# A change to a kernel

A Trainium2 kernel in raw Bass. Each change is traced through the code before it is run; then its result is given, and at the end why.

## The inputs

From the reference program:

~~~python
D_MODEL = 2048
BATCH = 1
SEQ = 256
DEPTH = 2
N_A_LAYERS = max(DEPTH // 2, 1)
N_B_LAYERS = DEPTH - N_A_LAYERS
SSM_EXPAND = 2
D_INNER = SSM_EXPAND * D_MODEL
SSM_HEAD_DIM = 64
SSM_HEADS = D_INNER // SSM_HEAD_DIM
SSM_GROUPS = 8
D_STATE = 128
D_CONV = 4
CHUNK = 128
GN = SSM_GROUPS * D_STATE
CONV_DIM = D_INNER + 2 * GN
D_IN_PROJ = D_INNER + CONV_DIM + SSM_HEADS
ATT_HEAD_DIM = 64
ATT_HEADS = D_MODEL // ATT_HEAD_DIM
KV_HEADS = 4
Q_PER_KV = ATT_HEADS // KV_HEADS
Q_WIDTH = ATT_HEADS * ATT_HEAD_DIM
KV_WIDTH = KV_HEADS * ATT_HEAD_DIM
WINDOW = 128
ROT_DIM = ATT_HEAD_DIM // 4
ROPE_THETA = 500000.0
ALPHA = (2.0 * DEPTH) ** 0.25
BETA = (8.0 * DEPTH) ** -0.25
EPS = 1e-5
DEPTH_2 = 1
N_MIXERS = 2
GRID_W = 64
NA_HEADS = 16
NA_HEAD_DIM = D_MODEL // NA_HEADS
WIN_H = 8
WIN_W = 16
ML_PROJ_FACTOR = 2
ML_INNER = ML_PROJ_FACTOR * D_MODEL
ML_HEADS = 4
ML_HEAD_DIM = ML_INNER // ML_HEADS
ML_QKV_BLOCK = 4
ML_CONV_K = 4
ML_CHUNK = 64
MLP_HIDDEN = 4 * D_MODEL
def setup_inputs(seed=0):
    out = dict(first_inputs(seed))
    for name, value in second_inputs(seed + 1).items():
        if name != "x":
            out[name + "_2"] = value
    return out
def setup_inputs(seed=0):
    import zlib
    import numpy as np
    out = dict(_drawn_inputs(seed))
    spreads = {}
    factors = {'a_conv_b': 5.252,
     'a_norm_w': 7.383,
     'kv_b': 8.0,
     'b_q_bias': 8.0,
     'b_sinks': 8.0,
     'norm_mix_2': 7.775,
     'norm_mlp_2': 9.415,
     'na_q_gain_2': 8.0,
     'na_k_gain_2': 8.0,
     'na_rel_bias_2': 2.903}
    for name, (base, spread) in spreads.items():
        noise = np.random.default_rng([zlib.crc32(name.encode()), seed]).standard_normal(out[name].shape)
        drawn = base * np.exp(spread * noise) if base else spread * noise
        out[name] = __import__('jax').numpy.asarray(drawn.astype(out[name].dtype))
    for name, factor in factors.items():
        out[name] = (out[name] * factor).astype(out[name].dtype)
    return out
~~~

## The kernel

This version passes the check below. Parts that the changes do not touch are left out, as marked.

~~~python
from contextlib import ExitStack
import numpy as np
import concourse.bass as bass
from concourse import mybir
F32 = mybir.dt.float32
F32R = mybir.dt.float32r
I32 = mybir.dt.int32
ALU = mybir.AluOpType
ACT = mybir.ActivationFunctionType
AX_X = mybir.AxisListType.X
P = 128
T = 256
TT = T // P
D = 2048
KT = D // P
PANEL = 512
NB = PANEL // P
RING = 4
UPP = KT // 2
# ... lines 20 to 25 left out
GROUPS = 8
# ... lines 27 to 29 left out
XS_TILES = INNER // P
B_TILE0, C_TILE0 = XS_TILES, XS_TILES + GROUPS
BC_PANELS = 2 * GROUPS * P // PANEL
# ... lines 33 to 48 left out
GW = 64
# ... lines 50 to 56 left out
NV_UNITS = D // PANEL * UPP
NSLOTS = NV_UNITS + UPP
TURN_Q, TURN_K = 3, 5
NH_LATE = 3 * NH // 4
KEPT_AT = {NV_UNITS - 1: (0, 1), NV_UNITS: (2, 3), NV_UNITS + 1: (4, 5)}
VALUES_AT = [UPP * (h // 4 + 1) + 2 * (h % 4) + 1 if h < NH_LATE else NV_UNITS + 1 + h - NH_LATE for h in range(NH)]
# ... lines 63 to 89 left out
def program(nc, xT, x, pos, conv_w, conv_b, dt_bias, a_log, d_skip, norm_w, w_in, w_out, kv_w, kv_b, b_in,
# ... lines 91 to 93 left out
    with es:
# ... lines 95 to 100 left out
        def place(name, shape, dt=F32, at=None):
            size = 4 * int(np.prod(shape[1:]))
            size = (size + 31) // 32 * 32
            if at is None:
                at = cursor[0]
                cursor[0] += size
            assert at + size <= 229344, (name, at, size)
            return nc.alloc_sbuf_tensor_at(name, list(shape), dt, offset=at)
# ... lines 109 to 146 left out
        zs = place("zs", [P, NB, T])
# ... lines 148 to 152 left out
        yl = place("yl", [P, XS_TILES, T], F32R, at=R)
        yh_at = cursor[0]
        yh = place("yh", [P, XS_TILES, T], F32R)
        xin = place("xin", [P, KT, T], at=yh_at)
        maskf = place("maskf", [P, 6 * P], at=yh_at + 4 * KT * T)
        self_ = place("self", [16, HPG], at=yh_at + 4 * KT * T + 24 * P)
# ... lines 159 to 164 left out
        xsg = place("xsg", [P, NB, T])
# ... lines 166 to 176 left out
        wdt = place("wdt", [P, KT, SSM_HEADS], at=a0)
        wdr = place("wdr", [P, KT, 2 * SSM_HEADS], F32R, at=a0 + 4096)
        dv = {}
        for n, name in enumerate(["dlo", "v", "nab", "dt", "da", "cum", "one"]):
            dv[name] = place("dt_" + name, [SSM_HEADS, T], at=yh_at + 1024 * n)
        cumh = place("cumh", [SSM_HEADS, T], F32R, at=yh_at + 7168)
        cuml = place("cuml", [SSM_HEADS, T], F32R, at=yh_at + 8192)
        ang = [place(f"ang{n}", [P, 2, TT, HALF], at=yh_at + 16384 + 4096 + 128 * n) for n in range(6)]
# ... lines 185 to 221 left out
        nP = place("nP", [P, 2, TT, T], at=R + 16384)
        nPT = place("nPT", [P, 2, TT, T], at=R + 16384 + 4096)
        oraw = [place(f"oraw{n}", [P, 2, T], at=R + 16384 + 8192 + 2048 * n if n < 4 else nsq_at + 2048 * (n - 4))
                for n in range(NH_LATE // 2)]
        junk = place("junk", [P, TT, D], at=R + 32768)
# ... lines 227 to 229 left out
        rl = place("rl", [P, 2, NB, T])
        sq = place("sq", [P, NB, T])
# ... lines 232 to 256 left out
        def feature_unit(pe, u, dyn, c, bank, ah, al):
            pe.wait_ge(S("lo_ready"), u + 1 + dyn * 8)
            for t in range(2):
                k = 2 * c + t
                for n in range(NB):
# ... lines 262 to 292 left out
        def _(sp):
# ... lines 294 to 299 left out
            with sp.Fori(1, BC_PANELS) as i:
                for c in range(UPP):
                    load_unit(sp, UPP + c, i - 1, v[c][:, :, bass.ds(i * PANEL + 2 * INNER, PANEL)])
            with sp.Fori(0, GROUPS) as i:
                for c in range(UPP):
                    load_unit(sp, UPP * BC_PANELS + c, i, v[c][:, :, bass.ds(i * PANEL + INNER, PANEL)])
            with sp.Fori(0, GROUPS) as i:
# ... lines 307 to 309 left out
            with sp.Fori(0, D // PANEL) as i:
# ... lines 311 to 315 left out
            def stream(first, n, w, col0=0):
                v = rows2(w)
                with sp.Fori(0, n) as i:
# ... lines 319 to 325 left out
            with sp.Fori(0, QUARTERS) as q:
                with sp.Fori(0, 4) as i:
                    for c in range(UPP):
                        load_unit(sp, MLP + c, q * 8 + i, v1[c][:, :, bass.ds(q * D + i * PANEL, PANEL)])
                with sp.Fori(0, 4) as i:
# ... lines 331 to 339 left out
        def _(pool):
# ... lines 341 to 388 left out
            def fetch(i):
                pool.wait_ge(S("silu_done"), BC_PANELS + 1 + i)
                wait(pool, "xt_ready", i)
                pool.tensor_copy(bg[:], tile(xbc, i + B_TILE0))
                pool.tensor_copy(xsg[:].rearrange("p a b -> p (a b)"), tile(xbc, i * NB, NB)).then_inc(S("group_in"), 1)
# ... lines 394 to 403 left out
            with pool.Fori(0, GROUPS - 2) as i:
# ... lines 405 to 445 left out
            pool.wait_ge(S("ln1_in"), 32)
            pool.wait_ge(S("x_ready"), 3 * UPP)
            v = g.done(pool.tensor_tensor(xtok[:, 0, :], xtok[:, 0, :], lnrow[:, 0, :], ALU.mult))
            g.wait(pool, v)
            pool.tensor_tensor(xtok[:, 0, :], xtok[:, 0, :], lnrow[:, 1, :], ALU.add).then_inc(S("x2_ready"), 1)
            rms_rstd(0)
            pool.wait_ge(S("x2_ready"), 1)
            pool.wait_ge(S("x2_ready_1"), 1)
            pool.wait_ge(S("pad_out"), 16)
            for r_ in range(ROWS):
                for i in range(ROWS):
                    at = (r_ % 2) * GW
                    src = bass.AP(bias_dram.tensor, (i - r_ + ROWS - 1) * NH * GW * PADW + GW - 1,
                                  [[PADW - 1, GW], [GW * PADW, NH], [1, GW]])
                    pool.dma_start(bias[at:at + GW, :, r_ // 2, i * GW:(i + 1) * GW], src).then_inc(S("bias_in"), 16)
            pool.wait_ge(S("bias_in"), 16 * ROWS * ROWS)
            for at in (0, GW):
                v = bias[at:at + GW].rearrange("p h t (i c) -> p (h t i) c", c=GW)
                n = NH * TT * ROWS
                lo = v[:, :, 0:GW - WW]
                a = g.done(pool.affine_select(out=lo, in_=lo, compare_op=ALU.is_ge, fill=NEG, base=WW // 2,
                                              pattern=[[0, n], [1, GW - WW]], channel_multiplier=-1))
                g.wait(pool, a)
                hi = v[:, :, WW:]
                g.done(pool.affine_select(out=hi, in_=hi, compare_op=ALU.is_ge, fill=NEG, base=WW // 2 - 1 - WW,
                                          pattern=[[0, n], [-1, GW - WW]], channel_multiplier=1))
            g.wait(pool, g.n)
            pool.sem_inc(S("bias_ready"), 1)
            for n in range(2):
                pool.wait_ge(S("nss_ready"), n + 1)
                v = g.done(pool.tensor_scalar(nvar[:, n], nss[:, n], 1.0 / ND, RMS_EPS, ALU.mult, ALU.add))
                g.wait(pool, v)
                pool.tensor_tensor(nrs[:, n], nvar[:, n], nhalf[:, 0:TT * NH].rearrange("p (a b) -> p a b", a=TT),
                                   ALU.pow).then_inc(S("nrs_ready"), 1)
            rms_rstd(1)
        @block.scalar
        def _(act):
            a = Steps(S("act_step"))
            small = ((cw[:], conv_w), (cb[:], conv_b), (nw[:], norm_w), (d2[:], d_skip), (dtb[:], dt_bias),
                     (alog[:], a_log), (gcol[:], ln_gc), (bcol[:], ln_bc), (rcol[:], gains),
                     (qg[:], q_gain), (kg[:], k_gain), (posi[:], pos),
                     (snk[:], sinks.rearrange("(a n) -> a n", a=1).to_broadcast([P, AH])),
                     (wdt[:], w_in[:, INNER + CONV_DIM:INNER + CONV_DIM + SSM_HEADS].rearrange(
                         "(k p) n -> p k n", p=P)))
            def load_small(some):
                for dst, src in some:
                    act.dma_start(dst, src).then_inc(S("small_in"), 16)
            load_small(small[:3])
            for c in range(4):
                act.wait_ge(S(f"x_in{c}"), 16)
                act.activation(xh[:, 4 * c:4 * c + 4, :], xin[:, 4 * c:4 * c + 4, :], ACT.Copy).then_inc(S("xh_ready"), 1)
                split_hi(act, c, 0)
            load_small(small[3:])
            for c in range(RING):
                split_hi(act, RING + c, 0)
            act.wait_ge(S("const_ready"), 1)
            act.wait_ge(S("ident_ready"), 1)
            act.activation(identr[:], ident[:], ACT.Copy)
            act.activation(mask[:], maskf[:], ACT.Copy)
            act.activation(sel[:], self_[:], ACT.Copy).then_inc(S("constr_ready"), 1)
            act.wait_ge(S("small_in"), 16 * SMALL)
            act.activation(wdr[:, :, 0:SSM_HEADS], wdt[:], ACT.Copy).then_inc(S("wdh_ready"), 1)
            for c in range(RING, UPP):
                split_hi(act, RING + c, 0)
            n = CONV_DIM // PANEL
            def silu(i, t):
                act.wait_ge(S("conv_done"), i + 1)
                v = tile(xbc, t, NB)
                act.activation(v, v, ACT.Silu).then_inc(S("silu_done"), 1)
            def silu_panel(i, t):
                for c in range(UPP):
                    split_hi(act, RING + UPP + c, i - 1)
                    if c == RING - 1:
                        silu(i - 1, t)
            silu_panel(1, B_TILE0)
            act.wait_ge(S("dt_mm"), 1)
            act.activation(dv["dlo"][:], ps[SSM_HEADS:P, 4, 0:T], ACT.Copy).then_inc(S("dlo_ready"), 1)
            act.activation(aexp[:], alog[:], ACT.Exp)
            act.wait_ge(S("nab_ready"), 1)
            s = a.done(act.activation(dv["nab"][:], dv["nab"][:], ACT.Exp))
            a.wait(act, s)
            act.activation(dv["nab"][:], dv["nab"][:], ACT.Ln, bias=ones[0:SSM_HEADS]).then_inc(S("ln_ready"), 1)
            act.wait_ge(S("cum_ready"), 1)
            act.activation(cumh[:], dv["cum"][:], ACT.Copy).then_inc(S("cumh_ready"), 1)
            with act.Fori(2, BC_PANELS + 1) as i:
                silu_panel(i, i * NB + (B_TILE0 - NB))
            act.wait_ge(S("ang_ready"), 1)
            act.wait_ge(S("halfpi_ready"), 1)
            act.activation(cs[:, 1], ang[3][:, 1], ACT.Sin)
            act.activation(cs[:, 0], ang[4][:, 1], ACT.Sin, scale=-1.0, bias=halfpi[:]).then_inc(S("cs_ready"), 1)
            with act.Fori(BC_PANELS + 1, n) as i:
                silu_panel(i, (i - (BC_PANELS + 1)) * NB)
            silu(n - 1, XS_TILES - NB)
            act.wait_ge(S("ncum_ready"), 1)
            def head(g, j):
                h = g * HPG + j
                act.wait_ge(S("diff_ready"), h + 1)
                wait(act, "m_ready", h - 1)
                o, b = Dm[:, j % 2], 4 + j % 2
                act.activation(o[:, 0:T], ps[:, b, 0:T], ACT.Exp, bias=cols(ncum[:, 0, :], h, 1))
                act.activation(o[:, T:], ps[:, b, T:3 * P], ACT.Exp,
                               bias=cols(ncum[:, 1, :], h, 1)).then_inc(S("exp_done"), 1)
            def output_hi(g):
                act.wait_ge(S("y3_ready"), g + 1)
                act.activation(tile(yh, g * NB, NB), tile(xbc, g * NB, NB), ACT.Copy).then_inc(S("yh_ready"), 1)
            def group(g, prev):
                for j in range(HPG):
                    head(g, j)
                    split_hi(act, Z + RING + j, g)
                    if prev is not None and j == 5:
                        output_hi(prev)
                act.wait_ge(S("unit_done"), Z + UPP + g * UPP)
                wait(act, "ms_done", g)
                act.activation(zs[:, 0:2, :].rearrange("p a b -> p (a b)"), ps[:, 0, :], ACT.Silu)
                act.activation(zs[:, 2:4, :].rearrange("p a b -> p (a b)"), ps[:, 1, :], ACT.Silu)\
                   .then_inc(S("acc_free0"), 1)
                act.wait_ge(S("y2_ready"), g + 1)
                act.activation(zs[:].rearrange("p a b -> p (a b)"), tile(xbc, g * NB, NB), ACT.Square)\
                   .then_inc(S("sq_ready"), 1)
            group(0, None)
            with act.Fori(1, GROUPS) as g:
                group(g, g - 1)
            for c in range(2 * UPP):
                split_hi(act, OUT + RING + c, 0)
                if c == LAST_SPREAD + 1:
                    output_hi(GROUPS - 1)
            with act.Fori(1, D // PANEL) as i:
                for c in range(2 * UPP):
                    split_hi(act, OUT + RING + c, i * 2)
            def scaled(prod, gain, shift):
                for kp in range(UPP):
                    act.wait_ge(S("xt_mm"), UPP * prod + kp + 1)
                    wait(act, "x_ready", UPP * prod + kp - 1 if kp > 1 or prod else 0)
                    for n in range(2):
                        k = 2 * kp + n
                        last = act.activation(xtmp[:, kp % 2, n, :], ps[:, 4 + kp % 4, n * T:(n + 1) * T], ACT.Identity,
                                              bias=shift[:, k:k + 1], scale=gain[:, k:k + 1])
                    last.then_inc(S("xtmp_ready"), 1)
            scaled(0, gcol[:, 0, :], bcol[:, 0, :])
            def splits(first, n, panel=None):
                with act.Fori(0, n) as i:
                    for c in range(UPP):
                        split_hi(act, first + RING + c, i)
                    if panel:
                        panel(i)
            def turned(prod, scale=None):
                for kp in range(UPP):
                    act.wait_ge(S("xt_mm"), UPP * (prod if prod < 3 else prod - 1) + kp + 1)
                    if scale is None:
                        last = act.activation(tile(xh, 2 * kp, 2), ps[:, 4 + kp % 4, :], ACT.Copy)
                    else:
                        for n in range(2):
                            k = 2 * kp + n
                            last = act.activation(xh[:, k, :], ps[:, 4 + kp % 4, n * T:(n + 1) * T], ACT.Copy,
                                                  scale=rcol[:, scale, k:k + 1])
# ... lines 601 to 645 left out
                last.then_inc(S("ssq_ready"), 1)
            act.wait_ge(S("g2_ready"), 2)
            scaled(2, g2col, b2col)
            def rows_pair(dst, col0, u0, l0):
                def body(i, before=None):
                    for s_ in range(2):
                        for c in range(UPP):
                            split_hi(act, u0 + RING + s_ * UPP + c, i * 2)
                        if before and s_ == 0:
                            before()
                        act.wait_ge(S("unit_done"), u0 + (s_ + 1) * UPP + i * (2 * UPP))
                        par = (l0 + s_) % 2
                        for m in range(TT):
                            at = i * (2 * PANEL) + (s_ * PANEL + col0)
                            v = dst[:, m, at:at + PANEL] if isinstance(at, int) else dst[:, m, bass.ds(at, PANEL)]
                            last = act.activation(v, ps[:, 2 * par + m, :], ACT.Copy, scale=rx[:, m:m + 1])
                        last.then_inc(S(f"acc_free{par}"), 1)
                return body
            def x2_squares():
                squares(0)
                act.wait_ge(S("rx_ready"), 1)
            body = rows_pair(nqt, 0, NQ, L_NQ)
            body(0, x2_squares)
            body(1)
            body = rows_pair(nkt, 0, NK, L_NK)
            with act.Fori(0, 2) as i:
                body(i)
            def heads_turned(dst, gain, first):
                for n in range(NH // 2):
                    act.wait_ge(S("nt_mm"), first + n + 1)
                    act.activation(tile(dst, 2 * n, 2), ps[:, 4 + n % 4, :], ACT.Copy, scale=gain[:])\
                       .then_inc(S("nt_turned"), 1)
            def v_rows(n):
                par = (L_NV + n) % 2
                act.wait_ge(S("unit_done"), NV + (n + 1) * UPP)
                for m in range(TT):
                    last = act.activation(nqt[:, m, n * PANEL:(n + 1) * PANEL], ps[:, 2 * par + m, :], ACT.Copy,
                                          scale=rx[:, m:m + 1])
                last.then_inc(S(f"acc_free{par}"), 1)
            def n_exp(h):
                act.wait_ge(S("nmax_ready"), h + 1)
                wait(act, "npt_mm", h - 1)
                wait(act, "nrec_ready", h - 1)
                for m in range(TT):
                    last = act.activation(nP[:, h % 2, m, :], nsb[:, h % 2, m, :], ACT.Exp, bias=nmax[:, h % 2, m:m + 1],
                                          accum_out=nsum[:, h % 2, m:m + 1])
                last.then_inc(S("nsum_ready"), 1)
            def n_weights(h):
                act.wait_ge(S("npt_mm"), h + 1)
                wait(act, "no_mm", h - 1)
                act.activation(nPT[:, h % 2].rearrange("p a b -> p (a b)"), ps[:, 6, :], ACT.Copy)\
                   .then_inc(S("npt_ready"), 1)
            def n_out(h):
                act.wait_ge(S("no_mm"), h + 1)
                src = ps[:, 7, (h % 2) * T:(h % 2 + 1) * T]
                if h < NH_LATE:
                    act.activation(oraw[h // 2][:, h % 2, :], src, ACT.Copy).then_inc(S("no_read"), 1)
                else:
                    act.activation(xh[:, h, :], src, ACT.Copy).then_inc(S("no_hi"), 1)
            def kept_hi(n):
                act.wait_ge(S("no_read"), 2 * n + 2)
                act.activation(tile(xh, 2 * n, 2), oraw[n][:].rearrange("p a b -> p (a b)"), ACT.Copy)\
                   .then_inc(S("no_hi"), 1)
            for j in range(NSLOTS):
                if j % UPP == 0 and 0 < j <= NV_UNITS:
                    v_rows(j // UPP - 1)
# ... lines 712 to 718 stand in the diff
                    heads_turned(nqT, qg, 0)
                if j == TURN_K:
                    heads_turned(nkT, kg, NH // 2)
                for h, v in enumerate(VALUES_AT):
                    if j == v - 1:
                        n_weights(h)
                for h, v in enumerate(VALUES_AT):
                    if j == v - 3:
                        n_exp(h)
# ... lines 728 to 733 stand in the diff
            def hidden_panel(q, i, s_):
                for c in range(UPP):
                    split_hi(act, MLP + RING + s_ * UPP + c, q * 8 + i * 2)
                act.wait_ge(S("unit_done"), MLP + (s_ + 1) * UPP + q * (8 * UPP) + i * (2 * UPP))
                par = (L_MLP + s_) % 2
                n = q * 4 + i * 2 + s_
                act.wait_ge(S("a_ready"), n + (-1 + 2))
                v = rl[:, s_]
                act.activation(v[:, 0:2, :].rearrange("p a b -> p (a b)"), ps[:, 2 * par, :], ACT.Relu)
                act.activation(v[:, 2:4, :].rearrange("p a b -> p (a b)"), ps[:, 2 * par + 1, :], ACT.Relu)\
                   .then_inc(S("relu_done"), 1)
                act.wait_ge(S("relu_done"), n + 1)
                act.sem_inc(S(f"acc_free{par}"), 1)
                act.activation(tile(ah, i * (2 * NB) + s_ * NB, NB), v.rearrange("p a b -> p (a b)"), ACT.Square)\
                   .then_inc(S("ah_ready"), 1)
            def down_splits(u0, dyn, n):
                for c in range(n):
                    split_hi(act, u0 + RING + c, dyn)
            def quarter(q, lastq):
                with act.Fori(0, 2) as i:
                    for s_ in range(2):
                        hidden_panel(q, i, s_)
                if not lastq:
                    with act.Fori(0, 4) as i:
                        down_splits(MLP + 4 * UPP, q * 8 + i, UPP)
                else:
                    with act.Fori(0, 3) as i:
                        down_splits(MLP + 4 * UPP, i + q * 8, UPP)
                    down_splits(MLP + 4 * UPP, q * 8 + 3, UPP - RING)
            with act.Fori(0, QUARTERS - 1) as q:
                quarter(q, False)
            quarter(QUARTERS - 1, True)
        @block.tensor
        def _(pe):
            def acc_free(par, k):
                pe.wait_ge(S(f"acc_free{par}"), k + 1)
            acc_free(0, 0)
            for c in range(UPP):
                pe.wait_ge(S("xl_ready"), c // 2 + 1)
                feature_unit(pe, XBC + c, 0, c, 0, xh, xl)
            pe.wait_ge(S("const_ready"), 1)
            pe.wait_ge(S("small_in"), 16 * SMALL)
            pe.matmul(ps[:, 7, 0:XS_TILES], e2[:], d2[:], start=True, stop=True).then_inc(S("dcol_mm"), 1)
            pe.wait_ge(S("wdl_ready"), 1)
            for n, a_ in enumerate((xh, xl)):
                for k in range(KT):
                    last = pe.matmul(ps[:, 4, 0:T], wdr[:, k, :], a_[:, k, :], start=(n == 0 and k == 0),
                                     stop=(n == 1 and k == KT - 1))
            last.then_inc(S("dt_mm"), 1)
            acc_free(1, 0)
            for c in range(UPP):
                feature_unit(pe, XBC + UPP + c, 0, c, 2, xh, xl)
            with pe.Fori(1, CONV_DIM // PANEL // 2) as i:
                for par in range(2):
                    acc_free(par, i)
                    for c in range(UPP):
                        feature_unit(pe, XBC + UPP * par + c, i * 2, c, 2 * par, xh, xl)
            def from_q1(t, n):
                return t[:, n, P:T] if isinstance(n, int) else \
                    t[:, bass.ds(n, 1), P:T].rearrange("p a b -> p (a b)")
            def group_start(g):
                pe.wait_ge(S("group_in"), g + 1)
                wait(pe, "cb_read", g)
                pe.matmul(ps[:, 2, 0:T], bg[:, 0:P], tile(xbc, g + C_TILE0), start=True, stop=True,
                          skip_group_check=True)
                pe.matmul(ps[:, 2, T:3 * P], bg[:, P:T], from_q1(xbc, g + C_TILE0), start=False, stop=True,
# ... lines 800 to 802 left out
                for c in range(2):
                    for n in range(NB):
# ... lines 805 to 869 left out
            with pe.Fori(1, GROUPS) as g:
# ... lines 871 to 882 left out
            with pe.Fori(1, D // PANEL // 2) as i:
# ... lines 884 to 897 left out
            def token_panels(first, l0, n, prod):
# ... lines 899 to 909 left out
                else:
                    with pe.Fori(0, n // 2) as i:
# ... lines 912 to 1014 left out
            for j in range(NSLOTS):
# ... lines 1016 to 1019 left out
                if j >= NV_UNITS:
# ... lines 1021 to 1041 left out
            with pe.Fori(0, QUARTERS) as q:
                with pe.Fori(0, 2) as i:
# ... lines 1044 to 1049 left out
                with pe.Fori(0, 2) as i:
# ... lines 1051 to 1057 left out
        def _(dve):
            d = Steps(S("dve_step"))
            dve.sem_inc(S("acc_free0"), 1)
            dve.sem_inc(S("acc_free1"), 1)
            for c in range(4):
                dve.wait_ge(S("xh_ready"), c + 1)
                dve.tensor_tensor(xl[:, 4 * c:4 * c + 4, :], xin[:, 4 * c:4 * c + 4, :],
                                  xh[:, 4 * c:4 * c + 4, :].bitcast(F32), ALU.subtract).then_inc(S("xl_ready"), 1)
                split_lo(dve, c, 0)
            for c in range(RING):
                split_lo(dve, RING + c, 0)
            dve.wait_ge(S("wdh_ready"), 1)
            dve.tensor_tensor(wdr[:, :, SSM_HEADS:], wdt[:], wdr[:, :, 0:SSM_HEADS].bitcast(F32),
                              ALU.subtract).then_inc(S("wdl_ready"), 1)
            for c in range(RING, UPP):
                split_lo(dve, RING + c, 0)
            dve.wait_ge(S("dcol_mm"), 1)
            dve.tensor_copy(dcol[:], ps[:, 7, 0:XS_TILES])
            dve.wait_ge(S("xl_ready"), 4)
            one = d.done(dve.memset(dv["one"][:], 1.0))
            def conv(i, par, t0):
                st = [None] * NB
                for k in range(KCONV):
                    for n in range(NB):
                        t = t0 + n
                        src = ps[:, 2 * par + n // 2, (n % 2) * T:(n % 2 + 1) * T]
                        wk = cw[:, bass.ds(t, 1), KCONV - 1 - k:KCONV - k].rearrange("p a b -> p (a b)")
                        if k == 0:
                            ins = dve.tensor_scalar(tile(xbc, t), src, wk, cb[:, bass.ds(t, 1)], ALU.mult, ALU.add)
                        else:
                            d.wait(dve, st[n])
                            v = xbc[:, bass.ds(t, 1), k:T].rearrange("p a b -> p (a b)")
                            ins = dve.scalar_tensor_tensor(v, src[:, 0:T - k], wk, v, ALU.mult, ALU.add)
                        if k < KCONV - 1:
                            st[n] = d.done(ins)
                ins.then_inc(S("conv_done"), 1)
                dve.wait_ge(S("conv_done"), i + 1)
                dve.sem_inc(S(f"acc_free{par}"), 1)
            pairs = CONV_DIM // PANEL // 2
            def conv_pairs(first, n, tile0):
                with dve.Fori(0, n) as i:
                    d.enter(i, 2 * NB * (KCONV - 1))
                    for par in range(2):
                        conv_panel(2 * first + par, i * 2, par, i * (2 * NB) + (tile0 + par * NB), True)
                    d.leave(n)
            def conv_panel(n, dyn, par, t0, more):
                dve.wait_ge(S("unit_done"), XBC + UPP * (n + 1) + dyn * UPP)
                conv(dyn + n, par, t0)
                if more:
                    for c in range(UPP):
                        split_lo(dve, RING + UPP * (n + 1) + c, dyn)
            conv_panel(0, 0, 0, B_TILE0, True)
            dve.wait_ge(S("dlo_ready"), 1)
            s = d.done(dve.scalar_tensor_tensor(dv["v"][:], ps[0:SSM_HEADS, 4, 0:T], dtb[:], dv["dlo"][:],
                                                ALU.add, ALU.add))
            d.wait(dve, s)
            dve.scalar_tensor_tensor(dv["nab"][:], dv["v"][:], -1.0, dv["v"][:], ALU.mult, ALU.min)\
               .then_inc(S("nab_ready"), 1)
            dve.wait_ge(S("ln_ready"), 1)
            dve.scalar_tensor_tensor(dv["dt"][:], dv["v"][:], 0.0, dv["nab"][:], ALU.max, ALU.add)\
               .then_inc(S("dt_ready"), 1)
            dve.wait_ge(S("dt_ready"), 1)
            s = d.done(dve.tensor_scalar(dv["da"][:], dv["dt"][:], aexp[:], -1.0, ALU.mult, ALU.mult))
            d.wait(dve, s)
            dve.tensor_tensor_scan(dv["cum"][:], dv["one"][:], dv["da"][:], 0.0, ALU.mult, ALU.add)\
               .then_inc(S("cum_ready"), 1)
# ... lines 1124 to 1130 stand in the diff
            pf = ang[0][:, 0, :, 0]
            dve.wait_ge(S("small_in"), 16 * SMALL)
            s = d.done(dve.tensor_copy(pf, posi[:]))
            d.wait(dve, s)
            th, kk, rr, r1, r2 = ang[1][:, 0], ang[1][:, 1], ang[2][:, 0], ang[2][:, 1], ang[3][:, 1]
            for n in range(HALF):
                f = float(np.float32(ROPE_THETA) ** np.float32(-2.0 * n / ROT))
                s = d.done(dve.tensor_scalar(th[:, :, n], pf, f, None, ALU.mult))
            d.wait(dve, s)
            s = d.done(dve.tensor_scalar(kk, th, 1.0 / (2 * np.pi), 1.5 * 2 ** 23, ALU.mult, ALU.add))
            d.wait(dve, s)
            s = d.done(dve.tensor_scalar(kk, kk, 1.5 * 2 ** 23, None, ALU.subtract))
            d.wait(dve, s)
            c1 = 6.28125
            c2 = float(np.float32(np.round((2 * np.pi - c1) * 2 ** 21) / 2 ** 21))
            c3 = 2 * np.pi - c1 - c2
            for src, c_, dst in ((th, c1, rr), (rr, c2, r1), (r1, c3, r2)):
                s = d.done(dve.scalar_tensor_tensor(dst, kk, -c_, src, ALU.mult, ALU.add))
                d.wait(dve, s)
            dve.scalar_tensor_tensor(ang[4][:, 1], r2, -1.0, r2, ALU.mult, ALU.max).then_inc(S("ang_ready"), 1)
            conv_pairs(BC_PANELS // 2, GROUPS // 2 - 1, 0)
            for par in range(2):
                n = BC_PANELS + GROUPS - 2 + par
                conv_panel(n, 0, par, XS_TILES + (par - 2) * NB, par == 0)
            dve.wait_ge(S("dtt_mm"), 1)
            dve.tensor_copy(dtt[:].rearrange("p a b -> p (a b)"), ps[:, 5, 0:2 * SSM_HEADS])
            dve.tensor_scalar(ncum[:].rearrange("p a b -> p (a b)"), ps[:, 5, 2 * SSM_HEADS:4 * SSM_HEADS], -1.0,
                              None, ALU.mult).then_inc(S("ncum_ready"), 1)
            dve.wait_ge(S("ncum_ready"), 1)
            def y_read(g, t):
                p_ = g * (HPG // 2) + t
                dve.wait_ge(S("y_done"), p_ * 2 + 2)
                v = tile(xbc, g * NB + t)
                dve.scalar_tensor_tensor(v, v, cols(dcol, g * NB + t, 1), ps[:, (3, 6)[t % 2], 0:T],
                                         ALU.mult, ALU.add).then_inc(S("y_read"), 1)
            def mean_square(g):
                dve.wait_ge(S("ms_done"), g + 1)
                wait(dve, "rs_ready", g)
                dve.tensor_scalar(ms2[:], ps[:, 7, 0:TT], 1.0 / PANEL, LN_EPS, ALU.mult, ALU.add)\
                   .then_inc(S("ms_read"), 1)
            def normed(g):
                dve.wait_ge(S("rb_ready"), g + 1)
                dve.wait_ge(S("y2_ready"), g + 1)
                for n in range(NB):
                    v = tile(xbc, g * NB + n)
                    last = dve.scalar_tensor_tensor(v, v, cols(nw, g * NB + n, 1), ps[:, 7, 0:T], ALU.mult, ALU.mult)
                last.then_inc(S("y3_ready"), 1)
            def output_lo(g):
                dve.wait_ge(S("yh_ready"), g + 1)
                dve.tensor_tensor(tile(yl, g * NB, NB), tile(xbc, g * NB, NB), tile(yh, g * NB, NB).bitcast(F32),
                                  ALU.subtract).then_inc(S("yl_ready"), 1)
            def group(g, prev):
                dve.wait_ge(S("cb_ready"), g + 1)
                wait(dve, "m_ready", g * HPG)
                dve.tensor_copy(CBs[:], ps[:, 2, 0:3 * P]).then_inc(S("cb_read"), 1)
                dve.wait_ge(S("xt_ready"), g + 1)
                wait(dve, "y_done", g * HPG)
                for c in range(2):
                    src = ps[:, (3, 7)[c], :].rearrange("p (h d) -> p h d", d=HD)
                    scale = cols(dtt[:, c, :], g * HPG, HPG).unsqueeze(2).to_broadcast([P, HPG, HD])
                    last = dve.tensor_tensor(xc[:, c, :].rearrange("p (h d) -> p h d", d=HD), src, scale, ALU.mult)
                last.then_inc(S("xc_ready"), 1)
                dve.wait_ge(S("cb_read"), g + 1)
                for j in range(HPG):
                    h = g * HPG + j
                    dve.wait_ge(S("exp_done"), h + 1)
# ... lines 1197 to 1211 left out
                v = tile(xbc, g * NB, NB)
                dve.tensor_tensor(v, v, zs[:].rearrange("p a b -> p (a b)"), ALU.mult).then_inc(S("y2_ready"), 1)
            group(0, None)
            with dve.Fori(1, GROUPS) as g:
# ... lines 1216 to 1244 left out
            with dve.Fori(1, 2) as i:
# ... lines 1246 to 1310 left out
            with dve.Fori(0, 2) as i:
                d.enter(i, 2 * TT)
                for s_ in range(2):
# ... lines 1314 to 1317 left out
                    for m in range(TT):
                        at = bass.ds(i * (2 * PANEL) + s_ * PANEL, PANEL)
                        s = d.done(dve.tensor_tensor(qt[:, m, at], ps[:, 2 * par + m, :], qbias[:, at], ALU.add))
# ... lines 1321 to 1380 left out
            with dve.Fori(0, 2) as i:
# ... lines 1382 to 1397 left out
            dve.wait_ge(S("xhat_ready"), 2 * D // PANEL)
            s = d.done(dve.tensor_tensor(xtok[:, 1, :], xtok[:, 1, :], lnrow[:, 0, :], ALU.mult))
            d.wait(dve, s)
            dve.tensor_tensor(xtok[:, 1, :], xtok[:, 1, :], lnrow[:, 1, :], ALU.add).then_inc(S("x2_ready_1"), 1)
            s = d.done(dve.tensor_scalar(qg[:], qg[:], NA_SCALE, None, ALU.mult))
            def head_squares(n, src, u0, l0):
                with dve.Fori(0, 2) as i:
                    d.enter(i, 4 * TT)
                    for s_ in range(2):
                        par = (l0 + s_) % 2
                        for c in range(UPP):
                            split_lo(dve, u0 + RING + s_ * UPP + c, i * 2)
                        dve.wait_ge(S(f"acc_free{par}"), 1 + ACC_BASE[par] + (l0 + s_) // 2 + 1 + i)
                        for m in range(TT):
                            v = src[:, m, bass.ds(i * (2 * PANEL) + s_ * PANEL, PANEL)]
                            s = d.done(dve.tensor_tensor(nsq[:, m], v, v, ALU.mult))
                            d.wait(dve, s)
                            s = d.done(dve.tensor_reduce(nss[:, n, m, bass.ds(i * (2 * NB) + s_ * NB, NB)],
                                                         nsq[:, m].rearrange("p (h d) -> p h d", d=ND), AX_X, ALU.add))
                    d.leave(2)
                d.wait(dve, d.n)
                dve.sem_inc(S("nss_ready"), 1)
            def scale_heads(n, t):
                dve.wait_ge(S("nrs_ready"), n + 1)
                for m in range(TT):
                    v = t[:, m, :].rearrange("p (h d) -> p h d", d=ND)
                    s = d.done(dve.tensor_tensor(v, v, nrs[:, n, m, :].unsqueeze(2).to_broadcast([P, NH, ND]), ALU.mult))
                d.wait(dve, s)
                dve.sem_inc(S("n_scaled"), 1)
            head_squares(0, nqt, NQ, L_NQ)
            head_squares(1, nkt, NK, L_NK)
            def shifted(h):
                if h == 0:
                    dve.wait_ge(S("bias_ready"), 1)
                dve.wait_ge(S("ns_mm"), h + 1)
                wait(dve, "nsum_ready", h - 1)
                dve.tensor_tensor(nsb[:, h % 2].rearrange("p a b -> p (a b)"), ps[:, 4 + h % 2, :],
                                  bias[:, h].rearrange("p a b -> p (a b)"), ALU.add).then_inc(S("ns_read"), 1)
                dve.wait_ge(S("ns_read"), h + 1)
                dve.tensor_reduce(nmax[:, h % 2, :], nsb[:, h % 2], AX_X, ALU.max, negate=True)\
                   .then_inc(S("nmax_ready"), 1)
            def normalised(h):
                dve.wait_ge(S("nsum_ready"), h + 1)
                s = d.done(dve.reciprocal(nrec[:, h % 2, :], nsum[:, h % 2, :]))
                d.wait(dve, s)
                for m in range(TT):
                    v = nP[:, h % 2, m, :]
                    last = dve.tensor_scalar(v, v, nrec[:, h % 2, m:m + 1], None, ALU.mult)
                last.then_inc(S("nrec_ready"), 1)
            def n_out(h):
                dve.wait_ge(S("no_hi"), NH_LATE // 2 + h - NH_LATE + 1)
                ins = dve.tensor_tensor(xl[:, h, :], ps[:, 7, (h % 2) * T:(h % 2 + 1) * T], xh[:, h, :].bitcast(F32),
                                        ALU.subtract)
                ins.then_inc(S("no_read"), 1)
                if h % 2:
                    dve.wait_ge(S("no_read"), h + 1)
                    dve.sem_inc(S("x_ready"), 1)
            def kept_lo(n):
                dve.wait_ge(S("no_hi"), n + 1)
                dve.tensor_tensor(tile(xl, 2 * n, 2), oraw[n][:].rearrange("p a b -> p (a b)"),
                                  tile(xh, 2 * n, 2).bitcast(F32), ALU.subtract).then_inc(S("x_ready"), 1)
            for j in range(NSLOTS):
                if j == 0:
                    scale_heads(0, nqt)
                if j == 2:
                    scale_heads(1, nkt)
                for h, v in enumerate(VALUES_AT):
# ... lines 1465 to 1471 stand in the diff
                    if j == v - 3:
                        shifted(h)
# ... lines 1474 to 1479 stand in the diff
                return dve.tensor_tensor(v, v, ps[:, 2 * par + m, :], ALU.add)
            for n in range(D // PANEL):
                par = (L_NO + n) % 2
                if n > 0:
                    for c in range(UPP):
                        split_lo(dve, NO + RING + n * UPP + c, 0)
                dve.wait_ge(S("unit_done"), NO + (n + 1) * UPP)
                for m in range(TT):
                    s = d.done(add_panel(n, m, par))
                d.wait(dve, s)
                dve.sem_inc(S(f"acc_free{par}"), 1)
                dve.sem_inc(S("x3_ready"), 1)
            turned(4, 1)
            dve.sem_inc(S("a_ready"), 2)
            def hidden_lo(q, i, s_):
                for c in range(UPP):
                    split_lo(dve, MLP + RING + s_ * UPP + c, q * 8 + i * 2)
                n = q * 4 + i * 2 + s_
                dve.wait_ge(S("relu_done"), n + 1)
                v = rl[:, s_].rearrange("p a b -> p (a b)")
                s = d.done(dve.tensor_tensor(sq[:].rearrange("p a b -> p (a b)"), v, v, ALU.mult))
                dve.wait_ge(S("ah_ready"), n + 1)
                d.wait(dve, s)
                k = i * (2 * NB) + s_ * NB
                dve.tensor_tensor(tile(al, k, NB), sq[:].rearrange("p a b -> p (a b)"), tile(ah, k, NB).bitcast(F32),
                                  ALU.subtract).then_inc(S("a_ready"), 1)
            def down(q, i, s_, final=False):
                par = (L_MLP + s_) % 2
                n = UPP - RING if final and (i, s_) == (1, 1) else UPP
                for c in range(n):
                    split_lo(dve, MLP + (4 + s_) * UPP + RING + c, q * 8 + i * 2)
                dve.wait_ge(S("unit_done"), MLP + (5 + s_) * UPP + q * (8 * UPP) + i * (2 * UPP))
                for m in range(TT):
                    at = i * 2 + s_
                    v = cols(xtok[:, m, :], at * PANEL, PANEL)
                    s = d.done(dve.scalar_tensor_tensor(v, ps[:, 2 * par + m, :], rsq[:, m:m + 1], v, ALU.mult, ALU.add))
                d.wait(dve, s)
                dve.sem_inc(S("x4_ready" if final else f"acc_free{par}"), 1)
                if final:
                    dve.sem_inc(S(f"acc_free{par}"), 1)
            def up(q):
                with dve.Fori(0, 2) as i:
                    d.enter(i, 2)
                    for s_ in range(2):
                        hidden_lo(q, i, s_)
                    d.leave(2)
            with dve.Fori(0, QUARTERS - 1) as q:
                d.enter(q, 4 + 4 * TT)
                saved = d.saved
                up(q)
                dve.wait_ge(S("rsq_ready"), 1)
                with dve.Fori(0, 2) as i:
                    d.enter(i, 2 * TT)
                    for s_ in range(2):
                        down(q, i, s_)
                    d.leave(2)
                d.saved = saved
                d.leave(QUARTERS - 1)
            up(QUARTERS - 1)
            for i in range(2):
                for s_ in range(2):
                    down(QUARTERS - 1, i, s_, final=True)
def kernel(**inputs):
    import concourse.bacc as bacc
    from concourse.bass_utils import run_bass_kernel_spmd
    a = {name: np.asarray(value) for name, value in inputs.items()}
    copy = np.ascontiguousarray
# ... lines 1547 to 1568 left out
~~~

## The check

Each version is built for the chip and then run in the instruction-level simulator with its race detector on. The run must end, and the outputs must be finite and agree with the reference within bounds. A version can fail by a data race, a semaphore race, a deadlock, NaN or inf, wrong values, a read of memory that it has not written, or a refusal by the build. The simulator fills memory that was never written with NaN and refuses most reads of bytes that still belong to an earlier tile.

## Change 1, to the kernel above

~~~diff
--- before.py
+++ after.py
@@ -712,7 +712,7 @@
                 split_hi(act, NV + RING + j, 0)
                 if j == NV_UNITS - 1:
                     act.wait_ge(S("unit_done"), NO)
-                if j in KEPT_AT:
+                if j == NV_UNITS - 1:
                     for n in KEPT_AT[j]:
                         kept_hi(n)
                 if j == TURN_Q:
@@ -728,6 +728,9 @@
                 for h, v in enumerate(VALUES_AT):
                     if j == v:
                         n_out(h)
+                if j >= NV_UNITS and j in KEPT_AT:
+                    for n in KEPT_AT[j]:
+                        kept_hi(n)
             splits(NO + UPP, 3)
             turned(4, 1)
             squares(1)
@@ -1124,7 +1127,7 @@
             dve.wait_ge(S("cumh_ready"), 1)
             dve.tensor_tensor(cuml[:], dv["cum"][:], cumh[:].bitcast(F32), ALU.subtract).then_inc(S("cuml_ready"), 1)
             for c in range(UPP):
-                if c == UPP // 2:
+                if c == 5:
                     conv_panel(1, 0, 1, B_TILE0 + NB, False)
                 split_lo(dve, RING + UPP * 2 + c, 0)
             conv_pairs(1, BC_PANELS // 2 - 1, B_TILE0 + 2 * NB)
@@ -1465,7 +1468,7 @@
                     if j == v - 2:
                         normalised(h)
                 split_lo(dve, NV + RING + j, 0)
-                if j in KEPT_AT:
+                if j == NV_UNITS - 1:
                     for n in KEPT_AT[j]:
                         kept_lo(n)
                 for h, v in enumerate(VALUES_AT):
@@ -1474,6 +1477,9 @@
                 for h, v in enumerate(VALUES_AT):
                     if j == v and h >= NH_LATE:
                         n_out(h)
+                if j >= NV_UNITS and j in KEPT_AT:
+                    for n in KEPT_AT[j]:
+                        kept_lo(n)
             def add_panel(i, m, par):
                 v = xtok[:, m, bass.ds(i * PANEL, PANEL)] if not isinstance(i, int) else \
                     xtok[:, m, i * PANEL:(i + 1) * PANEL]
~~~

### Trace

1. The diff, hunk by hunk.
 - ACT, slot loop: `kept_hi` for slots 32 and 33 moves from before the turns to the slot's end. It touches `oraw`, `xh`, `no_read`, `no_hi`.
 - DVE, `for c in range(UPP)` after `cuml`: `conv_panel(1, ...)` moves from c == 4 to c == 5. It touches `split_lo` units, `conv_done`, `acc_free1`, banks 2 and 3.
 - DVE, slot loop: `kept_lo` for slots 32 and 33 moves after `n_out`. It touches `oraw`, `xl`, `no_hi`, `x_ready`.

2. Numbers: UPP = 8, NV_UNITS = 32, NSLOTS = 40, NH_LATE = 12. `KEPT_AT` is 31:(0,1), 32:(2,3), 33:(4,5). `VALUES_AT` gives heads 8..11 at 25, 27, 29, 31 and heads 12..15 at 33..36.

3. Does the ACT move break the `no_hi` count? Increments now run: kept 0, 1 (slot 31), kept 2, 3 (slot 32), `n_out(12)` = 5, kept 4 = 6, kept 5 = 7, `n_out(13)` = 8. All come from ACT. `kept_lo(4)` waits only for `n + 1` = 5, which `n_out(12)` now meets before `kept_hi(4)` runs. On DVE, though, `n_out(12)` precedes it in slot 33 and waits for `NH_LATE // 2 + h - NH_LATE + 1` = 7, so both kept pieces have landed. That wait covers the gap.

4. `no_read`: `kept_hi(5)` needs 12, supplied by ACT's `n_out(0..11)`, the last in slot 31. DVE's thirteenth comes only after `no_hi` reaches 7, so no early increment fills it. `x_ready` keeps its order: `n_out(12)` is even and adds none, and kept 4 and 5 precede `n_out(13)` in slot 34. The meaning of each count is unchanged.

5. Could slot 33 cycle? ACT before kept 4, 5 runs `n_weights(13)`, `n_exp(15)`, `n_out(12)`. `n_exp(15)` needs `shifted(15)`, which DVE issues in slot 33 ahead of its own `n_out(12)`. `normalised(14)` is earlier still. PE's slot lines are left out; the printed lines show no cycle here. The `xh` overwrite stays behind `unit_done` >= NO in slot 31.

6. Now the convolution move. DVE's `conv_panel(0, ..., True)` splits units RING + 8 + c = 12..19. The changed loop splits RING + 16 + c = 20 + c. Formerly units 20, 21, 22, 23 preceded `conv_panel(1)`. Now 20, 21, 22, 23, 24 precede it.

7. Does PE block unit 24's split? With four ring places, its predecessor is unit 20, in panel 2 (units 16..23). That panel uses par 0 and needs `acc_free0` >= 2: one from the start, one from conv panel 0. It does not need `acc_free1`. PE can run unit 20 given its splits, so this side closes.

8. Who makes the high half of unit 24? ACT's `silu_panel(1, ...)` uses `split_hi(act, RING + UPP + c, i - 1)` with i = 1: units 12..19. After `cumh_ready`, the Fori starts at i = 2, dyn 1, each dyn worth 8 units (as in `u + 1 + dyn * 8`): units 20 + c. Its body: c = 0, 1, 2, 3 splits 20, 21, 22, 23; then `if c == RING - 1: silu(i - 1, t)` runs silu(1). Only afterwards comes c = 4, unit 24.

9. silu(1) begins `act.wait_ge(S("conv_done"), i + 1)`, that is, 2. `conv_done` rises once per `conv` on DVE: 1 from panel 0, 2 from panel 1. Panel 1 now stands behind DVE's `split_lo` of unit 24.

10. Does `split_lo(24)` depend on `split_hi(24)`? The helper's body is left out. Its role as the residual after the rounded high part matches the visible pairs: `xl` subtracts `xh` after `xh_ready`, and `wdr`'s low half waits for `wdh_ready`. A residual must wait for its high half. Then DVE waits for ACT's unit 24, ACT waits for `conv_done` 2, and DVE's `conv_panel(1)` is behind its own wait. The Trainium skill's PSUM page calls the ScalarE and VectorE queues strict FIFO, so neither passes its blocked instruction.

11. Could another increment open it? Only `conv` raises `conv_done`, and no other printed line splits unit 24's high half. The old placement, c == 4, used exactly the four units that ACT supplies before silu(1). The cycle does not depend on timing.

12. Weighing: the kept moves look sound, with the wait for 7 deciding them. The earlier convolution move closes a two-engine cycle on every schedule, resting on the natural high-to-low dependency in the omitted helper. The forecast is a hang early in the kernel, before any slot-loop line is reached.

Verdict before the run: it deadlocks (chance of passing: 4 in 100).

### Result

The version deadlocked.

~~~text
DeadlockException: Deadlock detected!
simulate(): machine quiescent with 19 timeline(s) still parked — deadlock:
  core 0 I-10279: parked on SemWait { wait: SyncWait { sync_type: semaphore, id: 151, ant_name: Some("hi_ready"), wait_mode: sem_ge_imm, wait_value: Some(25), wait_reg: None }, receive_overhead_ns: 7 }
  core 0 I-1136: parked on SemWait { wait: SyncWait { sync_type: semaphore, id: 121, ant_name: Some("silu_done"), wait_mode: sem_ge_imm, wait_value: Some(5), wait_reg: None }, receive_overhead_ns: 35 }
[cut]
~~~

## Trying a fix

Steps 8 to 10 found this cycle: `hi_ready` 25 is the count for unit 24, and `silu_done` 5 is `fetch(0)` starved behind it. The list is cut. Restoring `c == UPP // 2` puts panel 1 before that split; moving `silu` inside `silu_panel` instead would alter every panel that this helper handles.

~~~diff
--- before.py
+++ after.py
@@ -1128,5 +1128,5 @@
             dve.tensor_tensor(cuml[:], dv["cum"][:], cumh[:].bitcast(F32), ALU.subtract).then_inc(S("cuml_ready"), 1)
             for c in range(UPP):
-                if c == 5:
+                if c == UPP // 2:
                     conv_panel(1, 0, 1, B_TILE0 + NB, False)
                 split_lo(dve, RING + UPP * 2 + c, 0)
~~~

DVE again needs only units 20 to 23 before panel 1, the four that ACT rounds before `silu(1)`, so `conv_done` reaches 2 and unit 24 follows. No count or space changes. The kept moves stay and were not reached by the failed run; their risk is slots 32 and 33. There `n_out(12)` waits for `no_hi` 7 before `kept_lo(4)`, and `x_ready` keeps its order, so a pass is likely, with some doubt left by the omitted PE lines. Chance of passing: 93 in 100.

The patched version passed the check.

The pass confirms that the early cycle is gone and that the simulator accepts the kept moves on their own, since the patched version is the first kernel with those moves only; it was not run on a chip. The patch cures the fault and gives up the later place of `conv_panel(1, ...)`. Naming `fetch(0)` as the parked wait is likely, not shown.

## Why change 1 failed

The rule comes from the two loops: the low splits that DVE places before a panel's `conv` may not outnumber the high splits that ACT issues before its wait on that `conv`. Counted from unit 20, both numbers were four at `UPP // 2`, which is the most that the rule allows; at 5 the low splits were one too many. The PSUM page of the Trainium skill calls the ScalarE and VectorE queues strict FIFO, so a chip would hang as well (not run).

The trace in hindsight. The forecast was right, and by the real cause. Steps 8 and 9 decided it and hold. Step 10 inferred the wait inside the left-out `split_lo` helper; the message supports that inference, and so does the pass after one line was restored. Steps 3 to 5 and 12 judged the moved `kept_hi` and `kept_lo` calls sound with PE's slot lines left out. The patched version keeps those moves, which settles them for the simulator only.

To carry over. When a consumer panel is moved later among ring splits on one engine, or the other engine's wait for that panel is moved earlier, count from the same unit how many high halves the other engine issues before it waits for that panel; the low splits placed before the panel must not exceed that number.
